# A change to a kernel

A Trainium2 kernel in Tile. Each change is traced through the code before it is run; then its result is given, and at the end why.

## The inputs

From the reference program:

~~~python
D_MODEL = 1024
BATCH = 1
SEQ = 128
DEPTH = 2
DEC_BATCH = 1
DEC_SEQ = 512
PAST_LEN = 128
GRID_W = 64
MIX_W = D_MODEL // 2
N_BRANCH = 4
H_A = 4
DK_A = MIX_W // H_A
DV_A = MIX_W // H_A
W_B = MIX_W
LRU_BLOCKS = 8
LRU_BW = W_B // LRU_BLOCKS
LRU_C = 8.0
H_C = 4
DK_C = MIX_W // H_C
DV_C = MIX_W // H_C
H_D = 4
DK_D = MIX_W // H_D
DV_D = MIX_W // H_D
W_D = MIX_W
CONV_K = 4
CONV_LEFT = 2
CHUNK = 64
CHUNK_D = 16
ROPE_BASE = 10000.0
EPS = 1e-6
IN_SIZES = (MIX_W, MIX_W, MIX_W, MIX_W,
            MIX_W, MIX_W,
            MIX_W, MIX_W, MIX_W, MIX_W, 2 * H_C, 2 * H_C,
            MIX_W, 2 * MIX_W, MIX_W, MIX_W,
            N_BRANCH * D_MODEL)
IN_COLS = sum(IN_SIZES)
kernel_name = 'bidir_hybrid_retention_rglru_gdn_hgrn2_prefix_ctx'
_first_inputs = setup_inputs
_narrow_inputs = setup_inputs
~~~

The reference program's inputs, by name, type and shape:

~~~text
x_prompt: float32 [1, 128, 1024]
x_sample: float32 [1, 512, 1024]
state_ret: float32 [1, 2, 2, 4, 128, 128]
state_lru: float32 [1, 2, 2, 512]
state_gdn: float32 [1, 2, 2, 4, 128, 128]
state_hgrn: float32 [1, 2, 2, 4, 128, 128]
c: float32 [1, 1024]
c_ctx: float32 [1024]
norm_g: float32 [2, 1024]
w_mod: float32 [2, 1024, 3072]
b_mod: float32 [2, 3072]
w_in: float32 [2, 1024, 11792]
ret_decay: float32 [2, 2, 4]
lru_conv_w: float32 [2, 4, 512]
lru_conv_b: float32 [2, 512]
lru_gate_w: float32 [2, 2, 2, 8, 64, 64]
lru_gate_b: float32 [2, 2, 2, 512]
lru_lambda: float32 [2, 2, 512]
gdn_conv_w: float32 [2, 4, 1536]
gdn_a_log: float32 [2, 2, 4]
gdn_dt_bias: float32 [2, 2, 4]
gdn_norm_g: float32 [2, 128]
hgrn_lb: float32 [2, 2, 512]
hgrn_norm_g: float32 [2, 128]
w_branch: float32 [2, 4, 512, 1024]
w_out: float32 [2, 1024, 1024]
final_norm_g: float32 [1024]
~~~

## The kernel

This version passes the check below. Parts that the changes do not touch are left out, as marked.

~~~python
import math
from contextlib import ExitStack
import concourse.bass as bass
import concourse.tile as tile
from concourse import mybir
from concourse._compat import with_exitstack
import concourse._compat as _compat
def _warn_once_fixed(msg, *args, **kwargs):
    kwargs.pop("level", None)
_compat.warn_once_per_call_stack = _warn_once_fixed
_compat.log.warn_once_per_call_stack = _warn_once_fixed
try:
    import concourse.bass as _b
    _b.log.warn_once_per_call_stack = _warn_once_fixed
except Exception:
    pass
F32 = mybir.dt.float32
F32R = mybir.dt.float32r
I32 = mybir.dt.int32
AF = mybir.ActivationFunctionType
OP = mybir.AluOpType
DEPTH = 2
D = 1024
KD = 8
SC, SS = 128, 512
T = SC + SS
NT = T // 128
H = 4
HALVES = ((0, 256), (256, T))
EPS = 1e-6
PADW = 2 + SC + 3 + SS + 1
CONVW = SC + 3 + SS
GRID_W = 64
SEC = {}
# ... lines 35 to 40 left out
COLT = [(n, i) for n in ('aq', 'ak', 'av', 'az', 'bx', 'bz', 'cq', 'ck', 'cv', 'cz',
                         'dq', 'df', 'di', 'dz', 'mg')
        for i in range({'df': 8, 'mg': 32}.get(n, 4))]
CIDX = {c: j for j, c in enumerate(COLT)}
PAR = {}
# ... lines 46 to 52 left out
NPAR = _p + 8
CON = {}
# ... lines 55 to 60 left out
NCON = _c
def conv_off(t):
    return 0 if t == 0 else SC + 3 + 128 * (t - 1)
@with_exitstack
def hybrid_kernel(ctx: ExitStack, tc: tile.TileContext, I, O):
    nc = tc.nc
    V, G, A, PE = nc.vector, nc.gpsimd, nc.scalar, nc.tensor
    cp = ctx.enter_context(tc.tile_pool(name="consts", bufs=1))
    wp = ctx.enter_context(tc.tile_pool(name="weights", bufs=1))
    up = ctx.enter_context(tc.tile_pool(name="work", bufs=1))
    psp = ctx.enter_context(tc.tile_pool(name="psum", bufs=1, space=bass.MemoryType.PSUM))
    dr = ctx.enter_context(tc.tile_pool(name="scratch", bufs=1, space=bass.MemoryType.DRAM))
    NU = 39
    QW, QL, QS = nc.sync, nc.sync, nc.sync
    def U(shape=None, dt=F32, name="u"):
        if shape is None:
            shape = [128, T]
        return up.tile(shape, dt, tag="u", name=name, bufs=NU)
    NPU = 9
    def UP(shape=None, dt=F32, name="p"):
        return up.tile([128, T] if shape is None else shape, dt, tag="pu", name=name, bufs=NPU)
    def M2():
        t = psp.tile([128, 1024], F32, tag="m2", name="m2", bufs=2)
        return t[:, :T]
    def M1():
        return psp.tile([128, 512], F32, tag="m1", name="m1", bufs=2)
    def t3(ap, n=NT):
        return ap.rearrange("p (t c) -> p t c", t=n)
    def ts(t):
        return slice(128 * t, 128 * t + 128)
    cs0 = cp.tile([128, KD, 2], F32, name="cs0")
    nc.sync.dma_start(cs0, I['ccol'])
    par = cp.tile([128, NPAR], F32, name="par")
    nc.sync.dma_start(par, I['params'])
    ident = cp.tile([128, 128], F32, name="ident")
    con = cp.tile([128, NCON], F32, name="con")
    lvm = cp.tile([128, 7, 128], I32, name="lvm")
    def K(name):
        a, w = CON[name]
        return con[:, a:a + w]
    def P(name, l, i=0, n=None):
        a, w = PAR[name]
        if n is None:
            n = w
        return par[:, a + l * w + i:a + l * w + i + n]
    def PB(name):
        a, w = PAR[name]
        return par[:, a:a + DEPTH * w]
    ones = cp.tile([128, 128], F32, name="ones")
    V.memset(ones, 1.0)
    mhalf = cp.tile([128, 1], F32, name="mhalf")
    V.memset(mhalf, -0.5)
    def small(w, name):
        return cp.tile([128, w], F32, name=name)
    scr = [cp.tile([128, 48], F32, name=f"scr{i}") for i in range(4)]
    def atanh2(out, z, w):
        z2, p = scr[2][:, :w], scr[3][:, :w]
        V.tensor_mul(z2, z, z)
        V.tensor_scalar(p, z2, 1.0 / 17, None, op0=OP.mult)
        for k in (15, 13, 11, 9, 7, 5, 3):
            V.scalar_tensor_tensor(p, p, 1.0 / k, z2, op0=OP.add, op1=OP.mult)
        V.scalar_tensor_tensor(p, p, 1.0, z, op0=OP.add, op1=OP.mult)
        V.tensor_scalar(out, p, 2.0, None, op0=OP.mult)
    def softplus(out, x, w):
        a, b = scr[0][:, :w], scr[1][:, :w]
        V.tensor_scalar(a, x, -1.0, None, op0=OP.mult)
        V.tensor_tensor(b, a, x, op=OP.min)
        A.activation(a, b, AF.Exp)
        V.tensor_scalar(b, a, 2.0, None, op0=OP.add)
        V.reciprocal(b, b)
        V.tensor_mul(a, a, b)
        atanh2(b, a, w)
        V.scalar_tensor_tensor(out, x, 0.0, b, op0=OP.max, op1=OP.add)
    lg, cpos, cneg, gbh, ea, ha, hb, hbn, ghg, ghh = (small(w, n) for n, w in (
        ('lg', 16), ('cpos', 16), ('cneg', 16), ('gbh', 32), ('ea', 16), ('ha', 16), ('hb', 16), ('hbn', 16), ('ghg', 2), ('ghh', 2)))
    sLt, sW = cp.tile([128, 1024], F32, name="sLt"), cp.tile([128, 1024], F32, name="sW")
    sX, sT = sW[:, :512], sW[:, 512:]
    def prepare():
# ... lines 139 to 168 left out
        for l in range(DEPTH):
            V.tensor_sub(le[:, 8 * l:8 * l + 8], lbp[l], lm)
        A.activation(le, le, AF.Exp)
        V.tensor_add(lr, le[:, :8], le[:, 8:])
        V.reciprocal(lr, lr)
# ... lines 174 to 184 left out
    x_dr = dr.tile([KD, 128, T], F32, name="x_dr")
    br_dr = [[[dr.tile([128, T], F32, name=f"br{l}{b}{i}") for i in range(4)] for b in range(4)]
             for l in range(DEPTH)]
    gc_dr = [dr.tile([40, 128], F32, name=f"gc{l}") for l in range(DEPTH)]
    wcnt = [0]
    def load_w(src, nk=8, m=128):
        raw = wp.tile([128, 8, 128], F32, tag="wraw", name="wraw", bufs=3)
        hi = wp.tile([128, 8, 128], F32R, tag="whi", name="whi", bufs=2)
        lo = wp.tile([128, 8, 128], F32R, tag="wlo", name="wlo", bufs=2)
        QW.dma_start(raw[:, :nk, :m], src)
        A.activation(hi[:, :nk, :m], raw[:, :nk, :m], AF.Copy)
        G.tensor_sub(lo[:, :nk, :m], raw[:, :nk, :m], hi[:, :nk, :m].bitcast(F32))
        return hi, lo
    def product(hi, lo, rh, rl, evac, nk=8, k0=0, m=128, halves=HALVES):
        for a, b in halves:
            ps = psp.tile([128, 512], F32, tag="pj", name="pj", bufs=2)
            n = 0
            for k in range(nk):
                for w, r in ((hi, rh), (hi, rl), (lo, rh)):
                    PE.matmul(ps[:m, :b - a], w[:, k0 + k, :m], r[k][:, a:b],
                              start=(n == 0), stop=(n == 3 * nk - 1))
                    n += 1
            evac(ps[:m, :b - a], a, b)
    def split(src, hi, lo):
        A.activation(hi, src, AF.Copy)
        G.tensor_sub(lo, src, hi.bitcast(F32))
    def ev_copy(dst, scale=None):
        def f(ps, a, b):
            if scale is None:
                A.activation(dst[:, a:b], ps, AF.Copy)
            else:
                A.activation(dst[:, a:b], ps, AF.Copy, scale=scale)
        return f
    def ev_pad(dst):
        def f(ps, a, b):
            if a == 0:
                G.memset(dst[:, 0:2], 0.0)
                G.memset(dst[:, 2 + SC:5 + SC], 0.0)
                G.memset(dst[:, PADW - 1:PADW], 0.0)
                A.activation(dst[:, 2:2 + SC], ps[:, :SC], AF.Copy)
                A.activation(dst[:, 5 + SC:5 + b], ps[:, SC:], AF.Copy)
            else:
                A.activation(dst[:, 5 + a:5 + b], ps, AF.Copy)
        return f
    def ev_silu2(dst):
        def f(ps, a, b):
            A.activation(dst[:, a:b], ps, AF.Tanh, scale=0.5)
            V.scalar_tensor_tensor(dst[:, a:b], dst[:, a:b], 1.0, ps, op0=OP.add, op1=OP.mult)
        return f
    def ev_tanh(dst):
        def f(ps, a, b):
            A.activation(dst[:, a:b], ps, AF.Tanh, scale=0.5)
        return f
    def transposes(src_of, n=NT):
        ps = M2()
        for t in range(n):
            PE.transpose(ps[:, ts(t)], src_of(t), ident)
        return ps
    def inv_norm(src3, scale, eps, name):
        ss = up.tile([128, NT], F32, tag="ss", name="ss", bufs=6)
        junk = up.tile([128, 128], mybir.dt.bfloat16, tag="junk", name="junk", bufs=2)
        for t in range(NT):
            A.activation(junk, src3[:, t, :], AF.Square, accum_out=ss[:, t:t + 1])
        V.tensor_scalar(ss, ss, scale, eps, op0=OP.mult, op1=OP.add)
        rs = up.tile([128, NT], F32, tag="rs", name=name, bufs=6)
        G.tensor_tensor(rs, ss, mhalf.to_broadcast([128, NT]), op=OP.pow)
        return rs
    def finish(pso, z2, gcol, eps, dst):
        o = U(name="fo")
        A.activation(o, pso, AF.Copy)
        rs = inv_norm(t3(o), 1.0 / 128, eps, "ors")
        dg = U(name="fdg")
        G.tensor_tensor(t3(dg), ident[:, None, :].to_broadcast([128, NT, 128]),
                        rs[:, :, None].to_broadcast([128, NT, 128]), op=OP.mult)
        yield
        ps = M2()
        for t in range(NT):
            PE.matmul(ps[:, ts(t)], o[:, ts(t)], dg[:, ts(t)], start=True, stop=True)
        br = U(name="fbr")
        V.scalar_tensor_tensor(br, ps, gcol, z2, op0=OP.mult, op1=OP.mult)
        nc.sync.dma_start(dst, br)
        yield
    def stream_stat(ss, n):
        st = M1()
        for t in range(n):
            PE.matmul(st[:, t:t + 1], ss[:, ts(t)], ones[:, 0:1], start=True, stop=True)
        v = up.tile([128, NT], F32, tag="ss", name="nv", bufs=6)
        V.tensor_scalar(v[:, :n], st[:, :n], 1.0 / D, EPS, op0=OP.mult, op1=OP.add)
        rs = up.tile([128, NT], F32, tag="rs", name="nrs", bufs=6)
        G.tensor_tensor(rs[:, :n], v[:, :n], mhalf.to_broadcast([128, n]), op=OP.pow)
        dg = U(name="ndg")
        V.tensor_tensor(t3(dg[:, :128 * n], n), ident[:, None, :].to_broadcast([128, n, 128]),
                        rs[:, :n, None].to_broadcast([128, n, 128]), op=OP.mult)
        return dg
    def stream_bc(dg, n):
        ps = M1()
        for t in range(n):
            PE.matmul(ps[:, ts(t)], ones, dg[:, ts(t)], start=True, stop=True)
        return ps[:, :128 * n]
    def sum_sq(x, ss, first):
        n = x.shape[-1]
        if first:
            A.activation(ss[:, :n], x, AF.Square)
        else:
            sq = U(name="sq")
            A.activation(sq[:, :n], x, AF.Square)
            V.tensor_add(ss[:, :n], ss[:, :n], sq[:, :n])
    mod = [cp.tile([128, 24, 2], F32, name=f"mod{l}") for l in range(DEPTH)]
    macc = [cp.tile([128, 24, 4], F32, name=f"macc{l}") for l in range(DEPTH)]
    csil = cp.tile([128, KD, 2], F32, name="csil")
    gsc = [cp.tile([128, KD, 2], F32, name=f"gsc{l}") for l in range(DEPTH)]
    def cond_silu():
        cs = []
        for g in range(2):
            for a in range(2):
                c, t = U([128, 512], name="cbc"), U([128, 512], name="cth")
                nc.sync.dma_start(c, I['cvec'][:, g, 512 * a:512 * a + 512])
                A.activation(t, c, AF.Tanh, scale=0.5)
                V.scalar_tensor_tensor(c, t, 1.0, c, op0=OP.add, op1=OP.mult)
                cs.append(c)
        return cs
    def mod_dots(l, cs, c):
        for a in range(2):
            w = UP([128, 512], name="wm")
            QW.dma_start(w, I['w_mod'][l, c, :, 512 * a:512 * a + 512])
            for g in range(2):
                junk = up.tile([128, 512], mybir.dt.bfloat16, tag="mjunk", name="mjunk", bufs=1)
                V.scalar_tensor_tensor(junk, w, 1.0, cs[2 * g + a], op0=OP.mult, op1=OP.mult,
                                       accum_out=macc[l][:, c, 2 * g + a:2 * g + a + 1])
    def modulation(l, cs, lo, hi):
# ... lines 315 to 323 left out
        if lo <= 8 and hi >= 16:
            V.scalar_tensor_tensor(gsc[l], mod[l][:, 8:16], 1.0,
                                   P('norm_g', l)[:, :, None].to_broadcast([128, KD, 2]),
                                   op0=OP.add, op1=OP.mult)
        if hi == 24:
            V.tensor_scalar(mod[l][:, 16:24], mod[l][:, 16:24], 0.5, None, op0=OP.mult)
    def h_part(l, k, x, rb, a, b, hh, hl):
        hk = U(name="hk")
        V.tensor_tensor(hk[:, a:b], x[:, a:b], rb, op=OP.mult)
        for g, (s0, s1) in enumerate(((0, SC), (SC, T))):
            p, q = max(a, s0), min(b, s1)
            if p < q:
                A.activation(hk[:, p:q], hk[:, p:q], AF.Identity, scale=gsc[l][:, k, g:g + 1],
                             bias=mod[l][:, k, g:g + 1])
        if k % 2:
            V.tensor_copy(hh[:, a:b], hk[:, a:b])
        else:
            A.activation(hh[:, a:b], hk[:, a:b], AF.Copy)
        (G if k % 2 else V).tensor_sub(hl[:, a:b], hk[:, a:b], hh[:, a:b].bitcast(F32))
    def h_tiles():
        return [U(dt=F32R, name="hh") for _ in range(KD)], [U(dt=F32R, name="hl") for _ in range(KD)]
    def first_h():
        A.activation(csil, cs0, AF.Tanh, scale=0.5)
        V.scalar_tensor_tensor(csil, csil, 1.0, cs0, op0=OP.add, op1=OP.mult)
        xs, sst = [], [U(name="ss") for _ in HALVES]
        for k in range(KD):
            xt = U(name="x0")
            nc.sync.dma_start(xt, I['xT'][k])
            for i, (a, b) in enumerate(HALVES):
                sum_sq(xt[:, a:b], sst[i], k == 0)
            xs.append(xt)
            if k == 0:
                nc.sync.dma_start(ident, I['ident'])
                cs = cond_silu()
        dgs = [stream_stat(sst[i], (b - a) // 128) for i, (a, b) in enumerate(HALVES)]
        rbs = [stream_bc(dgs[i], (b - a) // 128) for i, (a, b) in enumerate(HALVES)]
        hh, hl = h_tiles()
        ps = M2()
        acc = macc[0]
        for k in range(KD):
            w = wp.tile([128, KD, 128], F32, tag="wraw", name="wm", bufs=3)
            QW.dma_start(w, I['w_shift'][k])
            for j in range(KD):
                PE.matmul(ps[:, 2 * k:2 * k + 2], w[:, j, :], csil[:, j, :], start=(j == 0), stop=(j == KD - 1))
            V.scalar_tensor_tensor(mod[0][:, k], ps[:, 2 * k:2 * k + 2], 0.5,
                                   P('b_mod', 0, k, 1).to_broadcast([128, 2]), op0=OP.mult, op1=OP.add)
            mod_dots(0, cs, 8 + k)
            av = acc[:, 8 + k].rearrange("p (g a) -> p g a", a=2)
            m = mod[0][:, 8 + k]
            V.tensor_tensor(m, av[:, :, 0], av[:, :, 1], op=OP.add)
            V.scalar_tensor_tensor(m, m, 0.5, P('b_mod', 0, 8 + k, 1).to_broadcast([128, 2]), op0=OP.mult, op1=OP.add)
            V.scalar_tensor_tensor(gsc[0][:, k], m, 1.0, P('norm_g', 0, k, 1).to_broadcast([128, 2]),
                                   op0=OP.add, op1=OP.mult)
            for i, (a, b) in enumerate(HALVES):
                h_part(0, k, xs[k], rbs[i], a, b, hh[k], hl[k])
        return hh, hl
    def layer(l, hh, hl):
        def proj(name, i, evac):
            hi, lo = load_w(I['w_in'][l, CIDX[name, i]])
            product(hi, lo, hh, hl, evac)
        gg = {}
        def gdn_gates():
            hi, lo = load_w(I['w_ab'][l], m=16)
            cab = UP([16, T], name="cab")
            product(hi, lo, hh, hl, ev_copy(cab), m=16)
            ps = M1()
# ... lines 390 to 392 left out
            def sm(name):
                return up.tile([128, NT, 8], F32, tag=name, name=name, bufs=1)
# ... lines 395 to 399 left out
            def fl(x):
                return x.rearrange("p t c -> p (t c)")
# ... lines 402 to 425 left out
        def gc_rows(d, h):
            R = U(name="R")
            src = gc_dr[l]
            nc.sync.dma_start(t3(R), bass.AP(tensor=src.tensor, offset=src.offset + (d * 4 + h) * 128,
                                             ap=[[0, 128], [1024, NT], [1, 128]]))
            return R
        def conv(xp, wcol, dst, bias=None):
            if bias is None:
                V.tensor_scalar(dst[:, :CONVW], xp[:, :CONVW], wcol(0), None, op0=OP.mult)
            else:
                V.tensor_scalar(dst[:, :CONVW], xp[:, :CONVW], wcol(0), bias, op0=OP.mult, op1=OP.add)
            for j in (1, 2, 3):
                V.scalar_tensor_tensor(dst[:, :CONVW], xp[:, j:j + CONVW], wcol(j), dst[:, :CONVW],
                                       op0=OP.mult, op1=OP.add)
        def gdn_in(h, S):
            for j, nm in enumerate(('ck', 'cq', 'cv')):
                xp = UP([128, PADW], name="xp")
                proj(nm, h, ev_pad(xp))
                yield
                S[nm] = xp
        def gdn_conv(h, S, nm):
            cs = U([128, PADW], name="cs")
            widx = {'cq': 0, 'ck': 4, 'cv': 8}[nm] + h
            conv(S.pop(nm), lambda j: P('gconv_w', l, 12 * j + widx, 1), cs)
            th = U([128, PADW], name="cth")
            A.activation(th[:, :CONVW], cs[:, :CONVW], AF.Tanh, scale=0.5)
            V.scalar_tensor_tensor(cs[:, :CONVW], th[:, :CONVW], 1.0, cs[:, :CONVW], op0=OP.add, op1=OP.mult)
            return cs
        def gdn_prep(h, S):
# ... lines 455 to 471 left out
            for d in range(2):
                R = gc_rows(d, h)
# ... lines 474 to 501 left out
        def gdn_solve(h, S):
            l_dr = dr.tile([2, 20, 1024], F32, tag="l_dr", name="l_dr", bufs=2)
# ... lines 504 to 519 left out
            for i in range(31):
                n, m = 31 - i, i // 2 + 1
                tv = sT[:, :m * n].rearrange("p (c r) -> p c r", r=n)
                V.tensor_tensor(tv, X3[:, :m, i:i + 1].to_broadcast([128, m, n]),
                                L3[:, i:i + 1, i + 1:].to_broadcast([128, m, n]), op=OP.mult)
                V.tensor_tensor(X3[:, :m, i + 1:], X3[:, :m, i + 1:], tv, op=OP.subtract)
                if i % 8 == 7:
                    yield
            xr = up.tile([128, 512], F32, tag="sxr", name="sxr", bufs=1)
            A.activation(xr[64:], sX[64:, ::-1], AF.Copy)
            d_dr = dr.tile([2, 20, 1024], F32, tag="d_dr", name="d_dr", bufs=2)
            for d in range(2):
                for q in range(2):
                    src = (sX if d == 0 else xr)[64 * d + 32 * q:64 * d + 32 * q + 20]
                    par_ = q if d == 0 else 1 - q
                    dst = bass.AP(tensor=d_dr.tensor, offset=d_dr.offset + d * 20480 + 32 * par_,
                                  ap=[[1024, 20], [64, 16], [1, 32]])
# ... lines 537 to 539 left out
        def gdn_inv(h, S, d):
            d_dr = S['d_dr']
            ct = up.tile([128, NT, 32], F32, tag="dcmp", name="dct", bufs=4)
            nc.sync.dma_start(ct, bass.AP(tensor=d_dr.tensor, offset=d_dr.offset + d * 20480,
                                          ap=[[32, 128], [4096, NT], [1, 32]]))
            cn = up.tile([128, NT, 32], F32, tag="dcmp", name="dcn", bufs=4)
            V.transpose(cn.rearrange("p t c -> p (t c)"), ct.rearrange("p t c -> p (t c)"))
            full = []
            for cmp_ in (ct, cn):
                f = U(name="dfull")
                G.tensor_tensor(f.rearrange("p (t b c) -> p t b c", t=NT, b=4),
                                cmp_[:, :, None, :].to_broadcast([128, NT, 4, 32]),
                                K('bm')[:, None, :, None].to_broadcast([128, NT, 4, 32]), op=OP.mult)
                full.append(f)
            yield
            Dt, Dn = full
# ... lines 556 to 581 left out
        def gdn_chain(h, S):
            kn, kt, vt = S['kn'], S['kt'], S['vt']
            SH, VN, QE = {}, {}, {}
            for d in range(2):
                SH[d] = U(name="gS")
                VN[d] = U(name="gvn")
                R = gc_rows(d, h)
                A.activation(R, R, AF.Exp)
                QE[d] = U(name="qe")
                G.tensor_tensor(QE[d], S['qn'], R, op=OP.mult)
            nc.sync.dma_start(SH[0][:, ts(1)], I['state_gdn'][l, 0, h])
            nc.sync.dma_start(SH[1][:, ts(4)], I['state_gdn'][l, 1, h])
            yield
            seq = {0: [0, 1, 2, 3, 4], 1: [0, 4, 3, 2, 1]}
            for n in range(5):
                for d in range(2):
                    t = seq[d][n]
                    c = 4 * d + h
                    def col(nm):
                        return gg[nm][:, t, c:c + 1]
                    if t == 0:
                        r = vt[:, ts(0)]
                    else:
                        ps = M1()
                        PE.matmul(ps[:, :128], kn[:, ts(t)], SH[d][:, ts(t)], start=True, stop=True)
                        r = up.tile([128, 128], F32, tag="r", name="r", bufs=3)
# ... lines 608 to 611 left out
                    if n < 4:
                        vk = up.tile([128, 128], F32, tag="vk", name="vk", bufs=3)
                        V.tensor_scalar(vk, ps[:, :128], col('kd'), None, op0=OP.mult)
                        ps = M1()
                        PE.matmul(ps[:, :128], kt[:, ts(t)], vk, start=True, stop=True)
                        if t == 0:
                            sn = up.tile([128, 128], F32, tag="sn", name="sn", bufs=2)
                            A.activation(sn, ps[:, :128], AF.Copy)
                            nc.sync.dma_start(O['new_gdn'][l, d, h], sn)
                        else:
                            t2 = seq[d][n + 1]
                            V.scalar_tensor_tensor(SH[d][:, ts(t2)], SH[d][:, ts(t)], col('etot'), ps[:, :128],
                                                   op0=OP.mult, op1=OP.add)
                yield
            S['z'] = UP(name="gz")
            proj('cz', h, ev_silu2(S['z']))
            yield
            ps = M2()
            for t in range(NT):
                ops = []
                for d in range(2):
                    ops.append((S['attn', d][:, ts(t)], VN[d][:, ts(t)]))
                    if t:
                        ops.append((QE[d][:, ts(t)], SH[d][:, ts(t)]))
                for n, (a, b) in enumerate(ops):
                    PE.matmul(ps[:, ts(t)], a, b, start=(n == 0), stop=(n == len(ops) - 1))
            yield from finish(ps, S['z'], ghg[:, l:l + 1], EPS * 128, br_dr[l][2][h])
        def hgrn_in(h, S):
            q = UP(name="hq")
            proj('dq', h, ev_silu2(q))
            yield
            S['q'] = q
            for d in range(2):
                th = UP(name="hth")
                proj('df', 4 * d + h, ev_tanh(th))
                c = 8 * l + 4 * d + h
                k = U(name="hk%d" % d)
                V.tensor_scalar(k, th, hbn[:, c:c + 1], hb[:, c:c + 1], op0=OP.mult, op1=OP.add)
                V.tensor_scalar(th, th, hb[:, c:c + 1], ha[:, c:c + 1], op0=OP.mult, op1=OP.add)
                V.tensor_scalar(th, th, 1e-30, None, op0=OP.max)
                S['f', d], S['k', d] = th, k
                yield
            v = UP(name="hv")
            proj('di', h, ev_copy(v))
            yield
            S['v'] = v
        def hgrn_mix(h, S):
# ... lines 659 to 661 left out
            cb = up.tile([128, 2, T], F32, tag="hcb", name="hcb", bufs=1)
            V.tensor_tensor(cb[:, 0], q, fb, op=OP.mult)
            V.tensor_tensor(cb[:, 1], q, ff, op=OP.mult)
            C, B_ = cb[:, 0], cb[:, 1]
            ps = transposes(lambda t: S['v'][:, ts(t)])
            vt = U(name="hvt")
            A.activation(vt, ps, AF.Copy)
# ... lines 669 to 676 left out
            for lev in range(7):
                B = 1 << lev
                nb = T // (2 * B)
                def hv(x, half):
                    return x.rearrange("p (b two o) -> p b two o", two=2, o=B)[:, :, half, :]
                def tv(x, half):
                    return x[:, :2 * nb].rearrange("p (b two) -> p b two", two=2)[:, :, half:half + 1] \
                        .to_broadcast([128, nb, B])
# ... lines 685 to 697 left out
                for i, x in enumerate((tf, tb)):
                    n = up.tile([128, T // 2], F32, tag="htot%d" % i, name="htot", bufs=2)
# ... lines 700 to 707 left out
            for d, x in enumerate((kf, kb)):
                ps = transposes(lambda t: x[:, ts(t)])
                kt = U(name="hkt")
                A.activation(kt, ps, AF.Copy)
                yield
                SH[d] = U(name="hS")
                yield from states(d, kt, vt, SH[d], 'hgrn', h, lambda t: tot[d][:, t:t + 1])
            S['z'] = UP(name="hz")
            proj('dz', h, ev_silu2(S['z']))
            yield
# ... lines 718 to 725 left out
        def states(d, kt, vt, SH, nm, h, dec):
            seq = [1, 2, 3, 4] if d == 0 else [4, 3, 2, 1]
            nc.sync.dma_start(SH[:, ts(seq[0])], I['state_' + nm][l, d, h])
            ps = M2()
            for t in [0] + seq[:3]:
                PE.matmul(ps[:, ts(t)], kt[:, ts(t)], vt[:, ts(t)], start=True, stop=True)
            sn = up.tile([128, 128], F32, tag="sn", name="sn", bufs=2)
            A.activation(sn, ps[:, ts(0)], AF.Copy)
            nc.sync.dma_start(O['new_' + nm][l, d, h], sn)
            for n in range(3):
                V.scalar_tensor_tensor(SH[:, ts(seq[n + 1])], SH[:, ts(seq[n])], dec(seq[n]), ps[:, ts(seq[n])],
                                       op0=OP.mult, op1=OP.add)
            yield
        rt = {}
        def ret_tables():
            dm = cp.tile([128, 4, 128], F32, tag="r_dm", name="r_dm")
            qd = cp.tile([128, 2, 4, 128], F32, tag="r_qd", name="r_qd")
            kd = cp.tile([128, 2, 4], F32, tag="r_kd", name="r_kd")
            gt = cp.tile([128, 8], F32, tag="r_gt", name="r_gt")
            lgl = lg[:, 8 * l:8 * l + 8]
            tab = U([128, 512], name="tab")
            nc.sync.dma_start(tab, I['tables'])
            dpos, dneg, iup, idn = (tab[:, 128 * i:128 * i + 128] for i in range(4))
            A.activation(gt, lgl, AF.Exp, scale=128.0)
            tmp = U([128, 128], name="r_tmp")
            for h in range(4):
                V.tensor_scalar(tmp, dneg, lgl[:, 4 + h:5 + h], None, op0=OP.mult)
                V.scalar_tensor_tensor(dm[:, h], dpos, lgl[:, h:h + 1], tmp, op0=OP.mult, op1=OP.add)
                A.activation(dm[:, h], dm[:, h], AF.Exp)
                V.tensor_add(dm[:, h], dm[:, h], ident)
                for d in range(2):
                    c = lgl[:, 4 * d + h:4 * d + h + 1]
                    A.activation(qd[:, d, h], iup if d == 0 else idn, AF.Exp, scale=c)
                    A.activation(kd[:, d, h:h + 1], K('cdn' if d == 0 else 'cup'), AF.Exp, scale=c)
            rt.update(dm=dm, qd=qd, kd=kd, gt=gt)
        def ret_in(h, S):
            for nm, sc_ in (('ak', 128.0 ** -0.5), ('aq', None), ('av', None)):
                x = UP(name="r" + nm)
                proj(nm, h, ev_copy(x, sc_))
                S[nm] = x
# ... lines 766 to 773 left out
        def ret_mix(h, S):
# ... lines 775 to 797 left out
            for d in range(2):
                SH[d] = U(name="rS")
                qs[d] = U(name="rqd")
                (G if d else V).tensor_tensor(t3(qs[d]), t3(q),
                                              rt['qd'][:, d, h][:, None, :].to_broadcast([128, NT, 128]), op=OP.mult)
                yield from states(d, kts[d], vt, SH[d], 'ret', h, lambda t: rt['gt'][:, 4 * d + h:4 * d + h + 1])
            S['z'] = UP(name="rz")
            proj('az', h, ev_silu2(S['z']))
            yield
# ... lines 807 to 812 left out
                    PE.matmul(ps[:, ts(t)], a, b, start=(n == 0), stop=(n == len(ops) - 1))
            yield from finish(ps, S['z'], 0.5, EPS, br_dr[l][0][h])
        lruo = up.tile([128, 2, 4], F32, tag="lruo", name="lruo", bufs=1)
        def lru_in(c, S):
            xp = UP([128, PADW], name="lxp")
            proj('bx', c, ev_pad(xp))
            xb = U([128, PADW], name="lxb")
            conv(xp, lambda j: P('conv_w', l, 4 * j + c, 1), xb, bias=P('conv_b', l, c, 1))
            S['x'] = xb
            yield
        def lru_mix(c, S):
            xb = S['x']
            gw = up.tile([128, 4, 128], F32, tag="lgw", name="lgw", bufs=2)
            nc.sync.dma_start(gw, I['lru_gw'][l, c])
            segs = ((0, SC, 0), (SC, 512, SC + 3), (512, T, 512 + 3))
            hs = []
            for d in range(2):
                gts = []
                for g in range(2):
                    ps = M2()
                    for a, b, o in segs:
                        PE.matmul(ps[:, a:b], gw[:, 2 * d + g, :], xb[:, o:o + b - a], start=True, stop=True)
                    t = U(name="lt")
                    bi = (l * 2 + d) * 8 + g * 4 + c
                    A.activation(t, ps, AF.Tanh, scale=0.5, bias=gbh[:, bi:bi + 1])
                    gts.append(t)
                tr, ti = gts
                ci = (l * 2 + d) * 4 + c
                cn, cpv = cneg[:, ci:ci + 1], cpos[:, ci:ci + 1]
                a = U(name="la")
                A.activation(a, tr, AF.Exp, scale=cn, bias=cn)
                A.activation(tr, tr, AF.Tanh, scale=cpv, bias=cpv)
                a2 = U(name="la2")
                A.activation(a2, a, AF.Square)
                V.scalar_tensor_tensor(tr, a2, 1.0, tr, op0=OP.add, op1=OP.mult)
                V.tensor_scalar(tr, tr, 1e-12, None, op0=OP.max)
                A.activation(tr, tr, AF.Sqrt)
                for x0, x1, o in ((0, SC, 0), (SC, T, SC + 3)):
                    V.scalar_tensor_tensor(ti[:, x0:x1], ti[:, x0:x1], 1.0, xb[:, o:o + x1 - x0],
                                           op0=OP.add, op1=OP.mult)
                V.scalar_tensor_tensor(ti, tr, 0.5, ti, op0=OP.mult, op1=OP.mult)
                hst = U(name="lh")
                for x0, x1, init in ((0, SC, 0.0), (SC, T, P('lru0', l, 4 * d + c, 1))):
                    s = slice(x0, x1) if d == 0 else slice(x1 - 1, x0 - 1 if x0 else None, -1)
                    V.tensor_tensor_scan(hst[:, s], a[:, s], ti[:, s], init, op0=OP.mult, op1=OP.add)
                e = SC - 1 if d == 0 else 0
                G.tensor_copy(lruo[:, d, c:c + 1], hst[:, e:e + 1])
                hs.append(hst)
                yield
            S['z'] = UP(name="lz")
            proj('bz', c, ev_silu2(S['z']))
            yield
            G.tensor_tensor(hs[0], hs[0], hs[1], op=OP.add)
            br = U(name="lbr")
            V.scalar_tensor_tensor(br, hs[0], 0.5, S['z'], op0=OP.mult, op1=OP.mult)
            nc.sync.dma_start(br_dr[l][1][c], br)
            if c == 3:
                nc.sync.dma_start(O['new_lru'][:, l], lruo)
            yield
        ys = [None] * KD
        yh, yl = [None] * KD, [None] * KD
        def merge(order):
            for n, b in enumerate(order):
                bh, bl = [], []
                for i in range(4):
                    raw = U(name="braw")
                    nc.sync.dma_start(raw, br_dr[l][b][i])
                    bh.append(U(dt=F32R, name="bh"))
                    bl.append(U(dt=F32R, name="bl"))
                    split(raw, bh[i], bl[i])
                yield
                for dt in range(KD):
                    tg = UP(name="mg")
                    proj('mg', 8 * b + dt, ev_tanh(tg))
                    if dt % 2 == 0:
                        wb = load_w(I['w_branch'][l, b, dt // 2])
                    if n == 0:
                        ys[dt] = U(name="y")
                    def ev(ps, a, e, dt=dt, n=n, tg=tg):
                        if n == 0:
                            V.scalar_tensor_tensor(ys[dt][:, a:e], tg[:, a:e], 1.0, ps, op0=OP.add, op1=OP.mult)
                        else:
                            V.scalar_tensor_tensor(tg[:, a:e], tg[:, a:e], 1.0, ps, op0=OP.add, op1=OP.mult)
                            (G if n < 3 else V).tensor_tensor(ys[dt][:, a:e], ys[dt][:, a:e], tg[:, a:e], op=OP.add)
                    product(wb[0], wb[1], bh, bl, ev, nk=4, k0=4 * (dt % 2))
                    if n == 3:
                        yh[dt], yl[dt] = U(dt=F32R, name="yh"), UP(dt=F32R, name="yl")
                        split(ys[dt], yh[dt], yl[dt])
                    yield
        def output(after_half):
            xn = [U(name="xn") for _ in range(KD)]
            for n, (a, b) in enumerate(HALVES):
                ss2 = U(name="ss")
                for dt in range(KD):
                    xt = xn[dt]
                    if n == 0:
                        nc.sync.dma_start(xt, I['xT'][dt] if l == 0 else x_dr[dt])
                    hi, lo = load_w(I['w_out'][l, dt])
                    def ev(ps, a, e, dt=dt, xt=xt):
                        for g, (s0, s1) in enumerate(((0, SC), (SC, T))):
                            p, q = max(a, s0), min(e, s1)
                            if p < q:
                                V.scalar_tensor_tensor(xt[:, p:q], ps[:, p - a:q - a], mod[l][:, 16 + dt, g:g + 1],
                                                       xt[:, p:q], op0=OP.mult, op1=OP.add)
                    product(hi, lo, yh, yl, ev, halves=HALVES[n:n + 1])
                    if l + 1 < DEPTH and n:
                        nc.sync.dma_start(x_dr[dt], xt)
                    sum_sq(xt[:, a:b], ss2, dt == 0)
                after_half(n, a, b, xn, ss2)
        return dict(gdn_gates=gdn_gates, gdn_in=gdn_in, gdn_prep=gdn_prep, gdn_solve=gdn_solve, gdn_inv=gdn_inv,
                    gdn_chain=gdn_chain, hgrn_in=hgrn_in, hgrn_mix=hgrn_mix, ret_tables=ret_tables,
                    ret_in=ret_in, ret_mix=ret_mix, lru_in=lru_in, lru_mix=lru_mix, merge=merge, output=output)
    def run_layer(f, l, extra):
        f['gdn_gates']()
        f['ret_tables']()
        st = {k: [{} for _ in range(4)] for k in 'GHRL'}
        ready = set()
        def gdn(h, S):
            yield from f['gdn_prep'](h, S)
            yield from f['gdn_solve'](h, S)
            for d in range(2):
                yield from f['gdn_inv'](h, S, d)
            yield from f['gdn_chain'](h, S)
        mix = {'G': gdn, 'H': f['hgrn_mix'], 'R': f['ret_mix'], 'L': f['lru_mix']}
        inp = {'G': f['gdn_in'], 'H': f['hgrn_in'], 'R': f['ret_in'], 'L': f['lru_in']}
        order = [(c[0], int(c[1])) for c in 'G0 H0 G1 H1 R0 G2 H2 R1 L0 G3 H3 R2 L1 R3 L2 L3'.split()]
        lanes = [[o for o in order if o[0] in ks] for ks in ('G', 'HRL')]
        cur = [None, None]
        def step(lane):
            if cur[lane] is None:
                if not lanes[lane] or lanes[lane][0] not in ready:
                    return False
                k, i = lanes[lane].pop(0)
                cur[lane] = mix[k](i, st[k][i])
            try:
                next(cur[lane])
            except StopIteration:
                cur[lane] = None
            return True
        rate = (4, 3)
        def advance():
            for n in range(max(rate)):
                for lane in range(2):
                    if n < rate[lane]:
                        step(lane)
        for k, i in order:
            for _ in inp[k](i, st[k][i]):
                advance()
            ready.add((k, i))
        while step(1):
            step(0)
        while step(0):
            pass
        for _ in f['merge']((0, 1, 3, 2)):
            if extra:
                next(extra, None)
        for _ in extra or ():
            pass
    def rest(l):
        cs = cond_silu()
        yield from modulation(l, cs, 16, 24)
        if l + 1 < DEPTH:
            yield from modulation(l + 1, cs, 0, 16)
# ... lines 976 to 978 left out
    for l in range(DEPTH):
        f = layer(l, hh, hl)
        run_layer(f, l, rest(l))
        nxt = []
        def after_half(n, a, b, xn, ss):
            rb = stream_bc(stream_stat(ss, (b - a) // 128), (b - a) // 128)
            if l + 1 < DEPTH:
                if n == 0:
                    nxt.extend(h_tiles())
                for k in range(KD):
                    h_part(l + 1, k, xn[k], rb, a, b, nxt[0][k], nxt[1][k])
            else:
                for k in range(KD):
                    V.scalar_tensor_tensor(xn[k][:, a:b], rb, par[:, a0 + k:a0 + k + 1], xn[k][:, a:b],
                                           op0=OP.mult, op1=OP.mult)
                    nc.sync.dma_start(O['y'][k, :, a:b], xn[k][:, a:b])
# ... lines 995 to 1008 left out
    def tiles(w, n):
        return np.ascontiguousarray(w.reshape(w.shape[0], w.shape[1] // 128, 128, n, 128).transpose(0, 3, 2, 1, 4))
# ... lines 1011 to 1020 left out
    gw = np.zeros((DEPTH, 4, 128, 4, 128), f)
# ... lines 1022 to 1029 left out
    def chan(a):
        n = a.shape[-1] // 128
        a = a.reshape(a.shape[:-1] + (n, 128))
        return np.moveaxis(a, -1, 0).reshape(128, -1)
    def bc(a):
        return np.broadcast_to(a.reshape(1, -1), (128, a.size))
# ... lines 1036 to 1069 left out
    tab = np.concatenate([d[n] for n in ('dpos', 'dneg', 'iup', 'idn')], 1).astype(f)
# ... lines 1071 to 1075 left out
_OUTS = {'y': (KD, 128, T), 'new_ret': (DEPTH, 2, H, 128, 128), 'new_lru': (128, DEPTH, 2, 4),
         'new_gdn': (DEPTH, 2, H, 128, 128), 'new_hgrn': (DEPTH, 2, H, 128, 128)}
def _post(r):
    import numpy as np
    y = r['y'].reshape(D, T).T
    lru = r['new_lru'].transpose(1, 2, 3, 0).reshape(1, DEPTH, 2, 512)
    return (np.ascontiguousarray(y[None, :SC]), np.ascontiguousarray(y[None, SC:]), r['new_ret'][None],
            np.ascontiguousarray(lru), r['new_gdn'][None], r['new_hgrn'][None])
def kernel(**inputs):
    import concourse.bacc as _bacc
    from concourse.bass_utils import run_bass_kernel_spmd as _run
    nc = _bacc.Bacc("TRN2", target_bir_lowering=False, num_devices=1)
    arrays = _prep(inputs)
    ins = {k: nc.dram_tensor(f"in_{k}", v.shape, mybir.dt.from_np(v.dtype), kind="ExternalInput").ap()
           for k, v in arrays.items()}
    outs = {k: nc.dram_tensor(f"out_{k}", s, F32, kind="ExternalOutput").ap() for k, s in _OUTS.items()}
    with tile.TileContext(nc) as tc:
        hybrid_kernel(tc, ins, outs)
    r = _run(nc, [{f"in_{k}": v for k, v in arrays.items()}], core_ids=[0])
    return _post({k: r.results[0][f"out_{k}"] for k in _OUTS})
~~~

## The check

Each version is built for the chip and then run in the instruction-level simulator with its race detector on. The run must end, and the outputs must be finite and agree with the reference within bounds. A version can fail by a data race, a semaphore race, a deadlock, NaN or inf, wrong values, a read of memory that it has not written, or a refusal by the build. The simulator fills memory that was never written with NaN and refuses most reads of bytes that still belong to an earlier tile. Tile gives a tile its slot at its first write; tiles of one tag take their slots in the order in which the code first writes them, while other ready work may be reordered; a deadlock over slots is found when the kernel is built.

## Change 1, to the kernel above

~~~diff
--- before.py
+++ after.py
@@ -70,17 +70,20 @@
     up = ctx.enter_context(tc.tile_pool(name="work", bufs=1))
     psp = ctx.enter_context(tc.tile_pool(name="psum", bufs=1, space=bass.MemoryType.PSUM))
     dr = ctx.enter_context(tc.tile_pool(name="scratch", bufs=1, space=bass.MemoryType.DRAM))
-    NU = 39
+    NU_0, NU_A, NU_B = 18, 14, 8
     QW, QL, QS = nc.sync, nc.sync, nc.sync
-    def U(shape=None, dt=F32, name="u"):
-        if shape is None:
-            shape = [128, T]
-        return up.tile(shape, dt, tag="u", name=name, bufs=NU)
-    NPU = 9
+    lane = [0]
+    NUS = (NU_0, NU_A, NU_B)
+    def U(shape=None, dt=F32, name="u", on=None):
+        ln = lane[0] if on is None else on
+        return up.tile([128, T] if shape is None else shape, dt, tag="u%d" % ln, name=name, bufs=NUS[ln])
+    def small_tile(shape, tag, bufs, name=None, dt=F32):
+        return up.tile(shape, dt, tag="%s%d" % (tag, lane[0]), name=name or tag, bufs=bufs)
+    NPU = 11
     def UP(shape=None, dt=F32, name="p"):
         return up.tile([128, T] if shape is None else shape, dt, tag="pu", name=name, bufs=NPU)
     def M2():
-        t = psp.tile([128, 1024], F32, tag="m2", name="m2", bufs=2)
+        t = psp.tile([128, 1024], F32, tag="m2%d" % (lane[0] > 1), name="m2", bufs=1)
         return t[:, :T]
     def M1():
         return psp.tile([128, 512], F32, tag="m1", name="m1", bufs=2)
@@ -188,7 +191,7 @@
     gc_dr = [dr.tile([40, 128], F32, name=f"gc{l}") for l in range(DEPTH)]
     wcnt = [0]
     def load_w(src, nk=8, m=128):
-        raw = wp.tile([128, 8, 128], F32, tag="wraw", name="wraw", bufs=3)
+        raw = wp.tile([128, 8, 128], F32, tag="wraw", name="wraw", bufs=2)
         hi = wp.tile([128, 8, 128], F32R, tag="whi", name="whi", bufs=2)
         lo = wp.tile([128, 8, 128], F32R, tag="wlo", name="wlo", bufs=2)
         QW.dma_start(raw[:, :nk, :m], src)
@@ -241,12 +244,12 @@
             PE.transpose(ps[:, ts(t)], src_of(t), ident)
         return ps
     def inv_norm(src3, scale, eps, name):
-        ss = up.tile([128, NT], F32, tag="ss", name="ss", bufs=6)
-        junk = up.tile([128, 128], mybir.dt.bfloat16, tag="junk", name="junk", bufs=2)
+        ss = small_tile([128, NT], "ss", 3)
+        junk = small_tile([128, 128], "junk", 2, dt=mybir.dt.bfloat16)
         for t in range(NT):
             A.activation(junk, src3[:, t, :], AF.Square, accum_out=ss[:, t:t + 1])
         V.tensor_scalar(ss, ss, scale, eps, op0=OP.mult, op1=OP.add)
-        rs = up.tile([128, NT], F32, tag="rs", name=name, bufs=6)
+        rs = small_tile([128, NT], "rs", 3)
         G.tensor_tensor(rs, ss, mhalf.to_broadcast([128, NT]), op=OP.pow)
         return rs
     def finish(pso, z2, gcol, eps, dst):
@@ -268,9 +271,9 @@
         st = M1()
         for t in range(n):
             PE.matmul(st[:, t:t + 1], ss[:, ts(t)], ones[:, 0:1], start=True, stop=True)
-        v = up.tile([128, NT], F32, tag="ss", name="nv", bufs=6)
+        v = small_tile([128, NT], "ss", 3)
         V.tensor_scalar(v[:, :n], st[:, :n], 1.0 / D, EPS, op0=OP.mult, op1=OP.add)
-        rs = up.tile([128, NT], F32, tag="rs", name="nrs", bufs=6)
+        rs = small_tile([128, NT], "rs", 3)
         G.tensor_tensor(rs[:, :n], v[:, :n], mhalf.to_broadcast([128, n]), op=OP.pow)
         dg = U(name="ndg")
         V.tensor_tensor(t3(dg[:, :128 * n], n), ident[:, None, :].to_broadcast([128, n, 128]),
@@ -297,7 +300,7 @@
         cs = []
         for g in range(2):
             for a in range(2):
-                c, t = U([128, 512], name="cbc"), U([128, 512], name="cth")
+                c, t = U([128, 512], name="cbc", on=1), U([128, 512], name="cth", on=1)
                 nc.sync.dma_start(c, I['cvec'][:, g, 512 * a:512 * a + 512])
                 A.activation(t, c, AF.Tanh, scale=0.5)
                 V.scalar_tensor_tensor(c, t, 1.0, c, op0=OP.add, op1=OP.mult)
@@ -328,7 +331,7 @@
         if hi == 24:
             V.tensor_scalar(mod[l][:, 16:24], mod[l][:, 16:24], 0.5, None, op0=OP.mult)
     def h_part(l, k, x, rb, a, b, hh, hl):
-        hk = U(name="hk")
+        hk = U(name="hk", on=0)
         V.tensor_tensor(hk[:, a:b], x[:, a:b], rb, op=OP.mult)
         for g, (s0, s1) in enumerate(((0, SC), (SC, T))):
             p, q = max(a, s0), min(b, s1)
@@ -347,7 +350,7 @@
         V.scalar_tensor_tensor(csil, csil, 1.0, cs0, op0=OP.add, op1=OP.mult)
         xs, sst = [], [U(name="ss") for _ in HALVES]
         for k in range(KD):
-            xt = U(name="x0")
+            xt = U(name="x0", on=2)
             nc.sync.dma_start(xt, I['xT'][k])
             for i, (a, b) in enumerate(HALVES):
                 sum_sq(xt[:, a:b], sst[i], k == 0)
@@ -361,7 +364,7 @@
         ps = M2()
         acc = macc[0]
         for k in range(KD):
-            w = wp.tile([128, KD, 128], F32, tag="wraw", name="wm", bufs=3)
+            w = wp.tile([128, KD, 128], F32, tag="wraw", name="wm", bufs=2)
             QW.dma_start(w, I['w_shift'][k])
             for j in range(KD):
                 PE.matmul(ps[:, 2 * k:2 * k + 2], w[:, j, :], csil[:, j, :], start=(j == 0), stop=(j == KD - 1))
@@ -525,7 +528,7 @@
                 V.tensor_tensor(X3[:, :m, i + 1:], X3[:, :m, i + 1:], tv, op=OP.subtract)
                 if i % 8 == 7:
                     yield
-            xr = up.tile([128, 512], F32, tag="sxr", name="sxr", bufs=1)
+            xr = sT
             A.activation(xr[64:], sX[64:, ::-1], AF.Copy)
             d_dr = dr.tile([2, 20, 1024], F32, tag="d_dr", name="d_dr", bufs=2)
             for d in range(2):
@@ -585,10 +588,9 @@
             for d in range(2):
                 SH[d] = U(name="gS")
                 VN[d] = U(name="gvn")
-                R = gc_rows(d, h)
-                A.activation(R, R, AF.Exp)
-                QE[d] = U(name="qe")
-                G.tensor_tensor(QE[d], S['qn'], R, op=OP.mult)
+                QE[d] = gc_rows(d, h)
+                A.activation(QE[d], QE[d], AF.Exp)
+                G.tensor_tensor(QE[d], S['qn'], QE[d], op=OP.mult)
             nc.sync.dma_start(SH[0][:, ts(1)], I['state_gdn'][l, 0, h])
             nc.sync.dma_start(SH[1][:, ts(4)], I['state_gdn'][l, 1, h])
             yield
@@ -615,7 +617,7 @@
                         ps = M1()
                         PE.matmul(ps[:, :128], kt[:, ts(t)], vk, start=True, stop=True)
                         if t == 0:
-                            sn = up.tile([128, 128], F32, tag="sn", name="sn", bufs=2)
+                            sn = small_tile([128, 128], "sn", 2)
                             A.activation(sn, ps[:, :128], AF.Copy)
                             nc.sync.dma_start(O['new_gdn'][l, d, h], sn)
                         else:
@@ -645,7 +647,7 @@
                 th = UP(name="hth")
                 proj('df', 4 * d + h, ev_tanh(th))
                 c = 8 * l + 4 * d + h
-                k = U(name="hk%d" % d)
+                k = UP(name="hk%d" % d)
                 V.tensor_scalar(k, th, hbn[:, c:c + 1], hb[:, c:c + 1], op0=OP.mult, op1=OP.add)
                 V.tensor_scalar(th, th, hb[:, c:c + 1], ha[:, c:c + 1], op0=OP.mult, op1=OP.add)
                 V.tensor_scalar(th, th, 1e-30, None, op0=OP.max)
@@ -729,7 +731,7 @@
             ps = M2()
             for t in [0] + seq[:3]:
                 PE.matmul(ps[:, ts(t)], kt[:, ts(t)], vt[:, ts(t)], start=True, stop=True)
-            sn = up.tile([128, 128], F32, tag="sn", name="sn", bufs=2)
+            sn = small_tile([128, 128], "sn", 2)
             A.activation(sn, ps[:, ts(0)], AF.Copy)
             nc.sync.dma_start(O['new_' + nm][l, d, h], sn)
             for n in range(3):
@@ -822,7 +824,7 @@
             yield
         def lru_mix(c, S):
             xb = S['x']
-            gw = up.tile([128, 4, 128], F32, tag="lgw", name="lgw", bufs=2)
+            gw = up.tile([128, 4, 128], F32, tag="lgw", name="lgw", bufs=1)
             nc.sync.dma_start(gw, I['lru_gw'][l, c])
             segs = ((0, SC, 0), (SC, 512, SC + 3), (512, T, 512 + 3))
             hs = []
@@ -877,8 +879,8 @@
                 for i in range(4):
                     raw = U(name="braw")
                     nc.sync.dma_start(raw, br_dr[l][b][i])
-                    bh.append(U(dt=F32R, name="bh"))
-                    bl.append(U(dt=F32R, name="bl"))
+                    bh.append(U(dt=F32R, name="bh", on=1))
+                    bl.append(U(dt=F32R, name="bl", on=1))
                     split(raw, bh[i], bl[i])
                 yield
                 for dt in range(KD):
@@ -887,7 +889,7 @@
                     if dt % 2 == 0:
                         wb = load_w(I['w_branch'][l, b, dt // 2])
                     if n == 0:
-                        ys[dt] = U(name="y")
+                        ys[dt] = U(name="y", on=2)
                     def ev(ps, a, e, dt=dt, n=n, tg=tg):
                         if n == 0:
                             V.scalar_tensor_tensor(ys[dt][:, a:e], tg[:, a:e], 1.0, ps, op0=OP.add, op1=OP.mult)
@@ -896,11 +898,11 @@
                             (G if n < 3 else V).tensor_tensor(ys[dt][:, a:e], ys[dt][:, a:e], tg[:, a:e], op=OP.add)
                     product(wb[0], wb[1], bh, bl, ev, nk=4, k0=4 * (dt % 2))
                     if n == 3:
-                        yh[dt], yl[dt] = U(dt=F32R, name="yh"), UP(dt=F32R, name="yl")
+                        yh[dt], yl[dt] = U(dt=F32R, name="yh", on=1), UP(dt=F32R, name="yl")
                         split(ys[dt], yh[dt], yl[dt])
                     yield
         def output(after_half):
-            xn = [U(name="xn") for _ in range(KD)]
+            xn = [U(name="xn", on=2) for _ in range(KD)]
             for n, (a, b) in enumerate(HALVES):
                 ss2 = U(name="ss")
                 for dt in range(KD):
@@ -938,23 +940,25 @@
         order = [(c[0], int(c[1])) for c in 'G0 H0 G1 H1 R0 G2 H2 R1 L0 G3 H3 R2 L1 R3 L2 L3'.split()]
         lanes = [[o for o in order if o[0] in ks] for ks in ('G', 'HRL')]
         cur = [None, None]
-        def step(lane):
-            if cur[lane] is None:
-                if not lanes[lane] or lanes[lane][0] not in ready:
+        def step(n):
+            if cur[n] is None:
+                if not lanes[n] or lanes[n][0] not in ready:
                     return False
-                k, i = lanes[lane].pop(0)
-                cur[lane] = mix[k](i, st[k][i])
+                k, i = lanes[n].pop(0)
+                cur[n] = mix[k](i, st[k][i])
+            lane[0] = n + 1
             try:
-                next(cur[lane])
+                next(cur[n])
             except StopIteration:
-                cur[lane] = None
+                cur[n] = None
+            lane[0] = 0
             return True
         rate = (4, 3)
         def advance():
             for n in range(max(rate)):
-                for lane in range(2):
-                    if n < rate[lane]:
-                        step(lane)
+                for i in range(2):
+                    if n < rate[i]:
+                        step(i)
         for k, i in order:
             for _ in inp[k](i, st[k][i]):
                 advance()
~~~

### Trace

1. Hunks in order.
- Tag `u` (39 slots) splits into `u0` (18), `u1` (14), `u2` (8), chosen by `lane[0]` or `on`. `small_tile` is added, `pu` goes from 9 to 11, and PSUM tag `m2` (2 slots) becomes `m20` and `m21`, one slot each.
- `load_w`: `wraw` 3 to 2 slots.
- `inv_norm`, `stream_stat`: `ss`, `rs` (3 slots) and `junk` (2) become per-lane tags.
- `cond_silu`: `c`, `t` on `u1`. `h_part`: `hk` on `u0`. `first_h`: `x0` on `u2`, `wm` on `wraw` with 2 slots.
- `gdn_solve`: `xr` becomes `sT`.
- `gdn_chain`: `QE[d]` is computed in place in the `gc_rows` tile. `sn` becomes per-lane here and in `states`.
- `hgrn_in`: `k` moves to `pu`. `lru_mix`: `lgw` 1 slot.
- `merge`: `bh`, `bl`, `yh` on `u1`, `ys` on `u2`. `output`: `xn` on `u2`.
- `step` sets `lane[0]` to 1 or 2 around `next`, then back to 0.

2. What holds `u0` during the mixers? `h_tiles()` calls `U(dt=F32R, name="hh")` with no `on`, at lane 0, so 16 tiles take 16 of the 18 slots. Every `proj` reads them through `product(hi, lo, hh, hl, evac)`, up to `proj('mg', 8 * b + dt, ...)` at the last trip of `merge`. Two slots rotate during the layer.

3. `first_h` on `u0`. `sst` takes 2 slots, `sq` tiles are released after each `tensor_add`, and `dgs` take 2 until `stream_bc`. `sst` and `dgs` are finished before the first `h_part`. Trip k=0: `hk`, `hh[0]`, `hl[0]` make 3. Trip k=7, first half: 14 + `hk` + 2 = 17. Second half: 16 + two `hk` at most = 18. This fits. `u2` holds eight `x0` tiles, 8 of 8, each last read in `h_part` at trip k. `u1` holds four `c` tiles plus transient `t` tiles, at most 8 of 14.

4. `output` on `u2`: `xn` needs 8 slots. `ys[dt]` is last read in `split(ys[dt], yh[dt], yl[dt])` inside `merge`, so all eight are free by then. `yh` puts 8 tiles on `u1` beside `bh`, `bl` (8): 16 names for 14 slots. `yh[dt]` is written in merge trip n=3, while the eight `bh`, `bl` tiles of n=3 are live.

5. Run n=3 of `merge` on `u1`. `bh[0..3]`, `bl[0..3]` are written first, 8 slots. Each is read by `product(wb[0], wb[1], bh, bl, ev, nk=4, k0=...)` on every dt from 0 to 7: `r[k][:, a:b]` covers k = 0..3 for `rh` and `rl`. `yh[dt]` is read only in `output` by `product(hi, lo, yh, yl, ev, ...)`, so it stays live.
- dt=0: 8 + `yh[0]` = 9.
- dt=3: 12.
- dt=5: 14, and the tag is full.
- dt=6: `yh[6]` needs a 15th slot. A `bh` or `bl` slot comes free only after the dt=7 product.

6. Does the dt=7 product depend on the write of `yh[6]`? By data it needs `tg`, `wb` (loaded at dt=6, `dt % 2 == 0`), `bh`, `bl` and a `pj` slot. None derives from `yh[6]`, and other ready work may be reordered. By slots: `tg = UP(name="mg")` at dt=7 is on tag `pu`, and the code writes `yl[6] = UP(name="yl")` before it. Tiles of one tag are first written in code order, so `tg` of dt=7 follows `yl[6]`. `yl[6]` is written by `G.tensor_sub(lo, src, hi.bitcast(F32))`, which reads `yh[6]`. So `tg` of dt=7 waits on `yh[6]`.

7. Does the branch product of dt=7 need `tg`? Its matmuls do not read `tg`, but they need `pj` slots: `psp.tile(..., tag="pj", bufs=2)`. Code order on `pj` at dt=7 is the `mg` projection half 0 and half 1, then the branch product half 0 and half 1. The two `mg` tiles take both slots. Each is released by `ev_tanh(tg)`, `A.activation(dst[:, a:b], ps, AF.Tanh, ...)`, whose first call is the first write of `tg`. The branch product's first `pj` tile therefore waits on that write.

8. The cycle closes:
- `yh[6]` waits for a `u1` slot.
- The slot waits for the dt=7 branch matmuls, the last readers of `bh`, `bl`.
- Those wait for a `pj` slot, which waits for the first write of `tg` at dt=7.
- That waits in tag order for `yl[6]`, which reads `yh[6]`.

The count of 14 is a lower bound on occupancy. The four `cs` tiles of `rest(l)` also sit on `u1` while `modulation` runs between merge trips; its loop is left out, and any overlap only moves the block to an earlier dt. Every schedule meets this deadlock in layer 0, and it is found at build.

9. The layer boundary on `u0`. `ss2` of half 0 is released after `stream_stat`. `nxt.extend(h_tiles())` grows to 16 with `hk` rotating: 17 or 18. In half 1, `ss2` is 17, and `sq`, `dg` and `hk` take the 18th in turn. It fits exactly, since the old `hh`, `hl` were last read in `merge`. `braw` tiles pass through the 2 spare slots and are released by `split`.

10. Mixer lanes. Lane 2 has 8 `u2` slots, lane 1 has 14 `u1` slots. In `lru_mix` at d=1 the live set is `hs[0]`, `tr`, `ti`, `a`, `a2`, `hst`: 6 of 8. `xb` sits on `u0`. The bodies of `hgrn_mix`, `ret_mix`, `gdn_prep` and `gdn_inv` are partly left out, so their peaks cannot be counted. `pu` gains two `k` tiles per HGRN head and two slots.

11. PSUM. `m20` 2 banks, `m21` 2 banks, `m1` 2, `pj` 2: 8 of 8, as before. In `finish`, `pso` is read by `A.activation(o, pso, AF.Copy)` before `ps = M2()` is written, so one slot per lane serves. In `lru_mix` each `ps` is drained by its Tanh before the next is written.

12. `xr = sT`. `sX, sT = sW[:, :512], sW[:, 512:]` are disjoint columns, so the reversed copy does not overlap its source. It writes partitions 64 to 127, and d=1 reads 64..83 and 96..115, all just written. `tv` is last read at i=30, and Tile orders the later write on `sW`.

13. `QE[d]` in place. The DMA in `gc_rows` fills all 640 columns, Exp rewrites them, and the GpSimd product has only SBUF operands with identical in and out patterns. The values match the old form.

14. Space per partition. `u` tiles go from 39 to 40 and `pu` from 9 to 11, about +7.7 KiB at roughly 2.6 KiB each. Extra `sn` and `junk` tags add about 1.5 KiB. Savings are `wraw` 4 KiB, `sxr` 2 KiB and `lgw` 2 KiB. Net growth is about 1 KiB, and the total cannot be formed from the printed lines.

15. Weighing. The cycle of step 8 rests on printed lines only and holds on every schedule. A slot shortage in the unprinted mixer bodies would be met earlier and would be a deadlock too. A refusal for space is possible but unsupported by any sum. The forecast is a deadlock over `u1` slots found at build, at the latest at `yh[6]` in the last trip of `merge` in layer 0.

Verdict before the run: it deadlocks (chance of passing: 4 in 100).

### Result

The version deadlocked.

~~~text
DeadlockException: Deadlock detected!
Tile lgw_18819 (needed by I-18820, InstDMACopy from kernel.py::828) is waiting for a slot of tag 'lgw' (without tag= or offset=, a tile's tag is its name) of pool 'work' (bufs=1); all of that tag's slots are held by lgw_17113.
Tile xn_11322 (needed by I-11545, InstDMACopy from kernel.py::911) is waiting for a slot of tag 'u2' of pool 'work' (bufs=8); all of that tag's slots are held by xn_11316, xn_11317, xn_11318, xn_11319, xn_11320, xn_11321, y_8677, y_8777.
Tile yh_11219 (needed by I-11221, InstActivation from kernel.py::212) is waiting for a slot of tag 'u1' of pool 'work' (bufs=14); all of that tag's slots are held by bh_10526, bh_10532, bh_10538, bh_10544, bl_10527, bl_10533, bl_10539, bl_10545, yh_10643, yh_10736, yh_10835, yh_10928, yh_11027, yh_11120.
Tile pj_11282 (needed by I-11283, InstMatmult from kernel.py::207) is waiting for a slot of tag 'pj' (without tag= or offset=, a tile's tag is its name) of pool 'psum' (bufs=2); all of that tag's slots are held by pj_11230, pj_11256.
Tile whi_11362 (needed by I-11365, InstActivation from kernel.py::198) is waiting for a slot of tag 'whi' (without tag= or offset=, a tile's tag is its name) of pool 'weights' (bufs=2); all of that tag's slots are held by whi_11184, whi_11327.
Tile wraw_11435 (needed by I-11438, InstDMACopy from kernel.py::197) is waiting for a slot of tag 'wraw' (without tag= or offset=, a tile's tag is its name) of pool 'weights' (bufs=2); all of that tag's slots are held by wraw_11361, wraw_11398.
If the tiles on a line above must be live at the same time, raise bufs= for their tag or give some of them another tag.
  line 1096, in kernel: with tile.TileContext(nc) as tc:
~~~

## Trying a fix

Steps 5 to 8 found this: `yh_11219` is `yh[6]`; eight `bh`/`bl` and six `yh` fill `u1`'s 14 slots, and `pj_11282` closes the cycle. The repair puts `yh[4..7]` into `u2` slots that `ys` leaves; `xn` moves to `u1` to keep those safe.

~~~diff
--- before.py
+++ after.py
@@ -899,9 +899,9 @@
                     product(wb[0], wb[1], bh, bl, ev, nk=4, k0=4 * (dt % 2))
                     if n == 3:
-                        yh[dt], yl[dt] = U(dt=F32R, name="yh", on=1), UP(dt=F32R, name="yl")
+                        yh[dt], yl[dt] = U(dt=F32R, name="yh", on=1 if dt < 4 else 2), UP(dt=F32R, name="yl")
                         split(ys[dt], yh[dt], yl[dt])
                     yield
         def output(after_half):
-            xn = [U(name="xn", on=2) for _ in range(KD)]
+            xn = [U(name="xn", on=1) for _ in range(KD)]
             for n, (a, b) in enumerate(HALVES):
                 ss2 = U(name="ss")
~~~

In the last merge trip `u1` holds at most 8 + 4 = 12 of 14, and `yh[4..7]` follow the splits that free `ys[0..3]`. In `output`, `u1` holds 4 `yh` and 8 `xn`, again 12, and `u2` holds 4. No slot is added. The remaining risks are a space refusal of the original change and a tight count on `u0`, 18 of 18, at the layer boundary; the layer 0 mixers likely already passed. Chance of passing: 83 in 100.

The patched version passed the check.

The run confirms that the patched version builds and passes the check, though it was not run on a chip. The patch cures the fault and adds no slot. It gives up some freedom to load `xn` early: with eight `bh`/`bl` and four `yh` on `u1`, two slots remain until the dt=7 branch products end. The two edits were not tested apart. By the code the move of `xn` is needed, but not to protect `yh[4..7]`, whose first writes come before those of `xn` anyway. It is `xn` that would lack slots: `yh[4..7]` are read until the last products of `output`, so with eight `xn` beside them `u2` would need 12 slots and has 8.

## Why change 1 failed

The rule, from the message and the check's description: a tile needs a free slot of its tag at its first write, and a tag's tiles are first written in code order. A tag therefore has to hold its peak of tiles that are live at once, unless the reader that frees a slot can run first.

Before the change, the 39-slot tag `u` covered these tiles, and each `ys[dt]` that `split` released left a slot for the next `yh`.

On a chip. The build stops while the instructions are being ordered, so no program exists and nothing reaches a chip.

The trace in hindsight. Step 5's count decided it, and steps 6 to 8 closed the cycle; the count and the cycle hold. Step 5 is wrong that `yh[dt]` is read only in `output`: `split` reads it too, in the `G.tensor_sub` that step 6 quotes. The count does not change. Step 10 overcounts `lru_mix`: `a2` and `tr` have had their last reads before `hst` is first written, so at most five of its six tiles are live at once. The message does not name the `pu` link of step 6, which rests on the code.

Steps 8 and 10 left doubts on left-out lines. No `cbc` tile is among the `u1` holders, and the stall lies in `merge`, so no earlier shortage in the mixers blocked it. The pass settles step 14's space doubt, since the patched version adds no slot or tag. It also bears out step 9: the patched version leaves `u0` at 18 slots and builds through the layer boundary. The trace named no second fault, and the run shows none.

To carry over. When one large tile tag is split into smaller tags, count for each new tag the peak live set, above all in loops where inputs read on every trip coexist with outputs kept past the loop. If the peak exceeds `bufs`, follow the data dependences and the first-write order of the tags to see whether the reader that frees a slot can still run.
